# A change to a kernel

A Trainium2 kernel in Tile. Each change is traced through the code before it is run; then its result is given, and at the end why.

## The inputs

From the reference program:

~~~python
D_MODEL = 2048
BATCH = 1
SEQ = 256
DEPTH = 1
HEAD_DIM = 128
GRID_W = 64
Q_BLOCK = 128
A_Q_HEADS = 8
A_KV_HEADS = 2
A_GROUP = A_Q_HEADS // A_KV_HEADS
B_HEADS = 8
WIN_ROWS_MAX = 8
WIN_COLS = 16
A_WIDTH = A_Q_HEADS * HEAD_DIM
B_WIDTH = B_HEADS * HEAD_DIM
MIX_WIDTH = A_WIDTH + B_WIDTH
A_KV_WIDTH = A_KV_HEADS * HEAD_DIM
IN_WIDTH = A_WIDTH + 2 * A_KV_WIDTH + 3 * B_WIDTH
D_FF = 4 * D_MODEL
PLE_DIM = 256
ROPE_THETA = 10000.0
ROPE_AXIS_DIM = HEAD_DIM // 2
NORM_EPS = 1e-6
CTX_LEN = 256
D_CONV = D_MODEL // 2
CONV_WIDTH = 31
CONV_PAD = (CONV_WIDTH - 1) // 2
D_HGRN = D_MODEL // 2
HGRN_HEAD_DIM = 128
HGRN_HEADS = D_HGRN // HGRN_HEAD_DIM
HGRN_CHUNK = 64
D_FF_2 = 4 * D_MODEL
N_MOD = 6
EPS = 1e-6
D_IN = 5 * D_HGRN + 2 * D_CONV + 2 * D_MODEL
_drawn_inputs = setup_inputs
def setup_inputs(seed=0):
    out = dict(first_inputs(seed))
    for name, value in second_inputs(seed + 1).items():
        if name != "x":
            out[name + "_2"] = value
    return out
def setup_inputs(seed=0):
    import zlib
    import numpy as np
    out = dict(_drawn_inputs(seed))
    spreads = {}
    factors = {'q_norm': 3.73,
     'k_norm': 3.203,
     'pre_ple_norm': 5.635,
     'ctx_2': 8.0,
     'c_ctx_2': 8.0,
     'b_mod_2': 3.637,
     'norm_pre_mix_2': 5.952,
     'norm_post_mix_2': 7.9,
     'norm_pre_mlp_2': 6.643,
     'norm_post_mlp_2': 7.849,
     'conv_dw_b_2': 64.0,
     'conv_ln_g_2': 64.0,
     'conv_ln_b_2': 200.0,
     'hgrn_lb_logits_2': 8.0,
     'hgrn_norm_g_2': 8.0}
    for name, (base, spread) in spreads.items():
        noise = np.random.default_rng([zlib.crc32(name.encode()), seed]).standard_normal(out[name].shape)
        drawn = base * np.exp(spread * noise) if base else spread * noise
        out[name] = __import__('jax').numpy.asarray(drawn.astype(out[name].dtype))
    for name, factor in factors.items():
        out[name] = (out[name] * factor).astype(out[name].dtype)
    return out
~~~

## The kernel

This version passes the check below. Parts that the changes do not touch are left out, as marked.

~~~python
import math
from collections import deque
from contextlib import ExitStack
import numpy as np
import concourse.bacc as bacc
import concourse.bass as bass
import concourse.tile as tile
from concourse import bass_utils, mybir
from concourse._compat import with_exitstack
F32 = mybir.dt.float32
F32R = mybir.dt.float32r
U8 = mybir.dt.uint8
AF = mybir.ActivationFunctionType
ALU = mybir.AluOpType
AX = mybir.AxisListType
P = 128
T = 256
D = 2048
KT = D // P
FF = 8192
NB = 512
HD = 128
EPS = 1e-6
SCALE = 1.0 / math.sqrt(HD)
NEG = -1.0e30
GRID_W = 64
CONV_W = 31
LOOK_DMA = 6
LOOK_SPLIT = 3
CREDIT = 1.4
VEC_A = 16
VEC_M = 102
VEC_C = 14
COLS = {}
def _col_layout():
    off = 0
    for name, n in (
        ("pre_mix_norm", 16), ("pre_mlp_norm", 16), ("pre_ple_norm", 16),
        ("norm_pre_mix_2", 16), ("norm_pre_mlp_2", 16), ("norm_post_mix_2", 16), ("norm_post_mlp_2", 16), ("c_2", 16), ("c_ctx_2", 16),
        ("b_mod_2", 96), ("conv_dw_b_2", 8), ("conv_ln_g_2", 8), ("conv_ln_b_2", 8),
        ("hgrn_norm_g_2", 8), ("hgrn_lb_logits_2", 32), ("conv_dw_w_2", 8 * CONV_W),
    ):
        COLS[name] = (off, n)
        off += n
    return off
NCOLS = _col_layout()
class Lhs:
    def __init__(self):
        self.parts, self.ready = {}, set()
    def put(self, k0, hi, lo):
        for i in range(hi.shape[1]):
            self.parts[k0 + i] = (hi[:, i], lo[:, i])
    def __getitem__(self, kt):
        return self.parts[kt]
class Unit:
    def __init__(self, mode, w, lhs, evac=None, kts=None, first=True, last=True, ps=None, pre=None,
                 half=None, tail=False):
        self.mode, self.w, self.lhs, self.evac = mode, w, lhs, evac
        self.kts = list(kts) if kts is not None else list(range(w.shape[0] // P))
        self.first, self.last, self.pre, self.half, self.tail = first, last, pre, half, tail
        self.ps = ps if ps is not None else {}
@with_exitstack
def tile_two_blocks(ctx: ExitStack, tc: tile.TileContext, a: dict):
    nc = tc.nc
    PS = bass.MemoryType.PSUM
    pool = lambda n, b, **kw: ctx.enter_context(tc.tile_pool(name=n, bufs=b, **kw))
    cp = pool("cp", 1)
    big = pool("big", 6)
    mid = pool("mid", 2)
# ... lines 70 to 74 left out
    rawp = pool("rawp", 6)
    hip = pool("hip", 4)
# ... lines 77 to 79 left out
    ctx.enter_context(tc.manual_schedule())
    act, dve, pool_e, pe = nc.scalar, nc.vector, nc.gpsimd, nc.tensor
    cnt = [0]
    def nm(s):
        cnt[0] += 1
        return f"{s}_{cnt[0]}"
    def slot(dt=F32):
        return big.tile([P, 4096], dt, tag="big", name=nm("big"))
    def slot8(dt=F32):
        return mid.tile([P, 2048], dt, tag="mid", name=nm("mid"))
    def t4(dt=F32):
        return tmp.tile([P, 1024], dt, tag="tmp", name=nm("tmp"))
    def t2():
        return t2p.tile([P, 512], F32, tag="t2", name=nm("t2"))
    def st(n):
        return stp.tile([P, 16], F32, tag="st", name=nm("st"))[:, 0:n]
    def bank():
        return msp.tile([P, 512], F32, tag="ms", name=nm("ms"))
    def lhs16(lhs):
        h, l = slot(F32R), slot(F32R)
        lhs.put(0, h.rearrange("p (k t) -> p k t", t=T), l.rearrange("p (k t) -> p k t", t=T))
        return lhs
    def lhs_pair(lhs, k0, t):
        s = t.rearrange("p (a k t) -> p a k t", a=2, t=T)
        lhs.put(k0, s[:, 0], s[:, 1])
        return s[:, 0], s[:, 1]
    def stt(out, in0, scalar, in1, op0=ALU.mult, op1=ALU.add):
        dve.scalar_tensor_tensor(out, in0, scalar, in1, op0=op0, op1=op1)
    def tt(out, in0, in1, op):
        dve.tensor_tensor(out=out, in0=in0, in1=in1, op=op)
    def ts(out, in0, s1, s2=None, op0=ALU.mult, op1=None):
        if op1 is None:
            dve.tensor_scalar(out, in0, s1, None, op0=op0)
        else:
            dve.tensor_scalar(out, in0, s1, s2, op0=op0, op1=op1)
    def actf(out, in_, func, **kw):
        act.activation(out=out, in_=in_, func=func, **kw)
    def f32(ap):
        return ap.bitcast(F32)
    cols = cp.tile([P, NCOLS], F32, name="cols")
    ident = cp.tile([P, P], F32, name="ident")
    ones = cp.tile([P, P], F32, name="ones")
    hmask = cp.tile([P, 14, 64], U8, name="hmask")
    nhalf = cp.tile([P, 1], F32, name="nhalf")
    modc = cp.tile([P, 128], F32, name="modc")
    silc = cp.tile([P, 32], F32, name="silc")
    lbt = cp.tile([P, 32], F32, name="lbt")
    sblk = cp.tile([P, 64], F32, name="sblk")
    def col(name, i=None):
        o, n = COLS[name]
        return cols[:, o:o + n] if i is None else cols[:, o + i:o + i + 1]
    lanes = {"a": deque(), "b": deque(), "c": deque()}
    credit = [0.0]
    def run_lane(k):
        q = lanes[k]
        if not q:
            return False
        try:
            credit[0] -= next(q[0]) or 0.0
        except StopIteration:
            q.popleft()
            return run_lane(k)
        return True
    def tick():
        credit[0] = max(min(credit[0] + CREDIT, CREDIT), -1.5)
        run_lane("a")
        for k in ("c", "b"):
            if credit[0] > 0:
                run_lane(k)
        n = 3 if len(vops) > 6 else 2
        while vops and n and (credit[0] > 0 or len(vops) > 4):
            vops.popleft()()
            credit[0] -= 0.67
            n -= 1
    def flush(ks="acb"):
        while any(run_lane(k) for k in ks):
            pass
    def need(lhs, kt):
        while kt not in lhs.ready:
            assert any(run_lane(k) for k in "acb"), "operand never made"
    def rms_pow(out, ss, n):
        tmpv = st(out.shape[1])
        ts(tmpv, ss, 1.0 / n, EPS, ALU.mult, ALU.add)
        pool_e.tensor_tensor(out=out, in0=tmpv, in1=nhalf.to_broadcast([P, out.shape[1]]), op=ALU.pow)
    def split_into(lhs, kt, src):
        hi, lo = lhs[kt]
        actf(hi, src, AF.Copy)
        tt(lo, src, f32(hi), ALU.subtract)
    def tr_block(src, b, lhs, s1, b1=None):
        for pr in range(2):
            pb = bank().rearrange("p (j t) -> p j t", j=2)
            for j in range(2):
                kt = 4 * b + 2 * pr + j
                for h in range(2):
                    pe.transpose(pb[:, j, h * P:(h + 1) * P], src[:, h, kt * P:(kt + 1) * P], ident)
            for j in range(2):
                kt = 4 * b + 2 * pr + j
                hi, lo = lhs[kt]
                if b1 is None:
                    actf(hi, pb[:, j], AF.Copy, scale=s1[:, kt:kt + 1])
                    stt(lo, pb[:, j], s1[:, kt:kt + 1], f32(hi), ALU.mult, ALU.subtract)
                else:
                    actf(hi, pb[:, j], AF.Identity, scale=s1[:, kt:kt + 1], bias=b1[:, kt:kt + 1])
                    y = t2()[:, 0:T]
                    if j == 0:
                        ts(y, pb[:, j], s1[:, kt:kt + 1], b1[:, kt:kt + 1], ALU.mult, ALU.add)
                    else:
                        actf(y, pb[:, j], AF.Identity, scale=s1[:, kt:kt + 1], bias=b1[:, kt:kt + 1])
                    tt(lo, y, f32(hi), ALU.subtract)
                lhs.ready.add(kt)
    nsl = lambda w, c0: w[:, c0:c0 + NB]
    subs = []
    def add(u):
        for i in range(0, len(u.kts), 2):
            subs.append((u, i, min(2, len(u.kts) - i)))
    raws, his, los = {}, {}, {}
    def emit_dma(i):
        u, k0, n = subs[i]
        raw = rawp.tile([P, 2, NB], F32, tag="raw", name=nm("raw"))
        r0 = u.kts[k0] * P
        nc.sync.dma_start(out=raw[:, 0:n], in_=u.w[r0:r0 + n * P, :].rearrange("(k p) n -> p k n", p=P))
        raws[i] = raw
    def emit_split(i):
        u, k0, n = subs[i]
        raw = raws.pop(i)
        hi = hip.tile([P, 2, NB], F32R, tag="whi", name=nm("whi"))
        lo = lop.tile([P, 2, NB], F32R, tag="wlo", name=nm("wlo"))
        actf(hi[:, 0:n], raw[:, 0:n], AF.Copy)
        tt(lo[:, 0:n], raw[:, 0:n], f32(hi[:, 0:n]), ALU.subtract)
        his[i], los[i] = hi, lo
    def emit_vec(i):
        u, k0, n = subs[i]
        u.evac(u, raws.pop(i), k0, n)
    def emit_mm(i):
        u, k0, n = subs[i]
        if k0 == 0:
            if u.pre is not None:
                u.pre()
            if u.first:
                u.ps["t"] = accp.tile([P, 1024], F32, tag="acc", name=nm("acc"))
        ps = u.ps["t"]
        held.append((his.pop(i), los.pop(i), [u.kts[k0 + j] for j in range(n)]))
        done = k0 + n == len(u.kts)
        tail = u.tail and k0 + 4 >= len(u.kts)
        if u.mode == "nat":
            for s in range(2):
                if s == 0:
                    nat_mm(u, ps, held[-1:], s)
                elif not tail:
                    nat_mm(u, ps, held, s)
                elif done:
                    u.half(ps, 0)
                    nat_mm(u, ps, held, s)
        else:
            hi, lo, kts = held[0]
            for j, kt in enumerate(kts):
                need(u.lhs, kt)
                xh, xl = u.lhs[kt]
                first, last = u.first and kt == u.kts[0], u.last and kt == u.kts[-1]
                for b in range(4):
                    o = ps[:, b * T:(b + 1) * T]
                    sl = slice(b * P, (b + 1) * P)
                    pe.matmul(o, lhsT=hi[:, j, sl], rhs=xh, start=first and b % 2 == 0, stop=False)
                    pe.matmul(o, lhsT=hi[:, j, sl], rhs=xl, start=False, stop=False)
                    pe.matmul(o, lhsT=lo[:, j, sl], rhs=xh, start=False, stop=last and b % 2 == 1)
        if not tail or done:
            held.clear()
        if done:
            credit[0] -= 1.2
            if u.half is not None:
                if not tail:
                    u.half(ps, 0)
                u.half(ps, 1)
            elif u.evac is not None:
                u.evac(ps)
    held = []
    def nat_mm(u, ps, parts, s):
        o = ps[:, s * NB:(s + 1) * NB]
        sl = slice(s * P, (s + 1) * P)
        for hi, lo, kts in parts:
            for j, kt in enumerate(kts):
                need(u.lhs, kt)
                xh, xl = u.lhs[kt]
                first, last = u.first and kt == u.kts[0], u.last and kt == u.kts[-1]
                pe.matmul(o, lhsT=xh[:, sl], rhs=hi[:, j], start=first, stop=False)
                pe.matmul(o, lhsT=xh[:, sl], rhs=lo[:, j], start=False, stop=False)
                pe.matmul(o, lhsT=xl[:, sl], rhs=hi[:, j], start=False, stop=last)
    rows = lambda ap: ap.rearrange("(s p) d -> p s d", p=P)
    H = {"x": slot().rearrange("p (s d) -> p s d", s=2), "dram": a["x"][0]}
    h, xin = H["x"], rows(a["x"][0])
    def spill():
        H["dram"] = drp.tile([T, D], F32, name=nm("xs"))
        pool_e.dma_start(out=rows(H["dram"]), in_=H["x"])
    def reload():
        H["x"] = slot().rearrange("p (s d) -> p s d", s=2)
        pool_e.dma_start(out=H["x"], in_=rows(H["dram"]))
    nc.sync.dma_start(out=ident, in_=a["ident"])
    nc.scalar.dma_start(out=cols, in_=a["cols"])
    def load_x(b):
        nc.sync.dma_start(out=h[:, :, b * NB:(b + 1) * NB], in_=xin[:, :, b * NB:(b + 1) * NB])
    dve.memset(ones, 1.0)
    dve.memset(nhalf, -0.5)
    lhs_in = lhs16(Lhs())
    def rowtile(dst, src, n):
        pool_e.dma_start(out=dst, in_=src.rearrange("(o n) -> o n", o=1).to_broadcast([P, n]))
    rstd0 = cp.tile([P, 2], F32, name="rstd0")
    rstd1 = cp.tile([P, 2], F32, name="rstd1")
    att = slot()
    qaT = att[:, 0:2048].rearrange("p (h t) -> p h t", h=8)
    kaT = att[:, 2048:2560].rearrange("p (h t) -> p h t", h=2)
    va = att[:, 2560:3072].rearrange("p (s c) -> p s c", s=2)
    tabs = att[:, 3072:4096].rearrange("p (k s d) -> p k s d", k=4, s=2)
    def start_task():
        ss = st(8)
        for b in range(4):
            tr_block(h, b, lhs_in, col("pre_mix_norm"))
            yield 0.0
        for b in range(4):
            for s in range(2):
                actf(t2(), h[:, s, b * NB:(b + 1) * NB], AF.Square, accum_out=ss[:, s * 4 + b:s * 4 + b + 1])
            if b == 1:
                yield 0.0
        s2 = st(2)
        dve.tensor_reduce(out=s2, in_=ss.rearrange("p (s b) -> p s b", s=2), axis=AX.X, op=ALU.add)
        rms_pow(rstd0, s2, D)
        yield 0.0
    def prep_task():
        for _ in range(8):
            yield 0.0
        silu_c()
        yield 0.1
        lg = col("hgrn_lb_logits_2").rearrange("p (d l h) -> p d l h", d=2, l=2)
        mx, e0, e1 = st(16), st(16), st(16)
        v = lambda x: x.rearrange("p (d h) -> p d h", d=2)
        tt(v(mx), lg[:, :, 0], lg[:, :, 1], ALU.max)
        tt(v(e0), lg[:, :, 0], v(mx), ALU.subtract)
        tt(v(e1), lg[:, :, 1], v(mx), ALU.subtract)
        actf(e0, e0, AF.Exp)
        actf(e1, e1, AF.Exp)
        tt(e1, e1, e0, ALU.add)
        dve.reciprocal(out=e1, in_=e1)
        tt(lbt[:, 0:16], e0, e1, ALU.mult)
        ts(lbt[:, 16:32], lbt[:, 0:16], -1.0, 1.0, ALU.mult, ALU.add)
        yield 0.6
        hm = t4()[:, 0:896].rearrange("p (l t) -> p l t", l=14)
        pool_e.dma_start(out=hm, in_=a["hmask"])
        for _ in range(4):
            yield 0.0
        dve.tensor_copy(hmask, hm)
        yield 1.0
        cs = t2().rearrange("p (k s d) -> p k s d", k=2, s=2)
        pool_e.dma_start(out=cs, in_=a["rope"])
        gq = t2()
        pool_e.dma_start(out=gq, in_=a["qkn"].rearrange("(o k) d -> o (k d)", o=1).to_broadcast([P, 512]))
        gq = gq.rearrange("p (k o d) -> p k o d", k=4, o=1)
        for _ in range(4):
            yield 0.0
        for k in range(4):
            tt(tabs[:, k], cs[:, k % 2], gq[:, k].to_broadcast([P, 2, HD]), ALU.mult)
        S["tabs"] = True
        yield 1.5
    lanes["a"].append(start_task())
    lanes["b"].append(prep_task())
    mixT = lhs16(Lhs())
    def ev_scaled(dst, ps, rstd):
        for s in range(2):
            actf(dst[:, s], ps[:, s * NB:(s + 1) * NB], AF.Copy, scale=rstd[:, s:s + 1])
    def norm_rope_task(nat, c0, nh, tab, dstT, key):
        x = nat[:, :, c0:c0 + nh * HD].rearrange("p s (h d) -> p s h d", d=HD)
        rot = t4().rearrange("p (s c) -> p s c", s=2)[:, :, 0:nh * HD].rearrange("p s (h d) -> p s h d", d=HD)
        tt(rot, x, x, ALU.mult)
        ss, rs = st(2 * nh), st(2 * nh)
        dve.tensor_reduce(out=ss.rearrange("p (s h) -> p s h", s=2), in_=rot, axis=AX.X, op=ALU.add)
        rms_pow(rs, ss, HD)
        yield 2.4
        rsb = rs.rearrange("p (s h o) -> p s h o", s=2, o=1)
        while "tabs" not in S:
            yield 0.0
        for s in range(2):
            tt(x[:, s], x[:, s], rsb[:, s].to_broadcast([P, nh, HD]), ALU.mult)
        yield 1.2
        cg, sg = tabs[:, tab], tabs[:, tab + 1]
        for s in range(2):
            xv = x[:, s].rearrange("p h (r i d) -> p h r i d", r=2, i=2)
            rv = rot[:, s].rearrange("p h (r i d) -> p h r i d", r=2, i=2)
            sv = sg[:, s].rearrange("p (o r i d) -> p o r i d", o=1, r=2, i=2)
            for i in range(2):
                tt(rv[:, :, :, i], xv[:, :, :, 1 - i], sv[:, :, :, i].to_broadcast([P, nh, 2, 32]), ALU.mult)
        yield 1.4
        for s in range(2):
            tt(x[:, s], x[:, s], cg[:, s:s + 1].to_broadcast([P, nh, HD]), ALU.mult)
            tt(x[:, s], x[:, s], rot[:, s], ALU.add)
        yield 2.4
        yield from tr_heads(nat, c0, nh, dstT, key)
    def tr_heads(nat, c0, nh, dstT, key):
        yield 0.0
        for p0 in range(0, nh, 2):
            pb = bank().rearrange("p (j t) -> p j t", j=2)
            for j in range(2):
                for s in range(2):
                    c = c0 + (p0 + j) * HD
                    pe.transpose(pb[:, j, s * P:(s + 1) * P], nat[:, s, c:c + HD], ident)
            actf(dstT[:, p0:p0 + 2], pb, AF.Copy)
            if p0 + 2 >= nh:
                S[key] = True
            yield 0.0
    def heads_task(hs, keys):
        n = len(hs)
        pt, ptT = {}, {}
        while any(k not in S for k in keys):
            yield 0.0
        for i in range(n + 2):
            if i >= 2:
                kt, _, _, v, _ = hs[i - 2]
                po = bank()[:, 0:T]
                w = ptT.pop(i - 2)
                for ks in range(2):
                    pe.matmul(po, lhsT=v[:, ks], rhs=w[:, ks], start=ks == 0, stop=ks == 1)
                split_into(mixT, kt, po)
                mixT.ready.add(kt)
            if 1 <= i <= n:
                w = pt.pop(i - 1)
                pb = bank().rearrange("p (k t) -> p k t", k=2)
                for ks in range(2):
                    for s in range(2):
                        pe.transpose(pb[:, ks, s * P:(s + 1) * P], w[:, s, ks * P:(ks + 1) * P], ident)
                wT = t2().rearrange("p (k t) -> p k t", k=2)
                actf(wT, pb, AF.Copy)
                ptT[i - 1] = wT
            if i < n:
                kt, qT, kT, v, bias = hs[i]
                pb = bank().rearrange("p (s k) -> p s k", s=2)
                for s in range(2):
                    pe.matmul(pb[:, s], lhsT=qT[:, s * P:(s + 1) * P], rhs=kT, start=True, stop=True)
                w = t2().rearrange("p (s k) -> p s k", s=2)
                src, sc = pb, SCALE
                if bias is not None:
                    row = lambda z: z.rearrange("p s (r c) -> p (s r) c", c=GRID_W)
                    stt(row(w), row(pb), SCALE, row(bias)[:, :, ::-1], ALU.mult, ALU.add)
                    src, sc = w, 1.0
                mx, sm = st(2), st(2)
                dve.tensor_reduce(out=mx, in_=src, axis=AX.X, op=ALU.max)
                ts(mx, mx, -sc)
                for s in range(2):
                    actf(w[:, s], src[:, s], AF.Exp, scale=sc, bias=mx[:, s:s + 1], accum_out=sm[:, s:s + 1])
                dve.reciprocal(out=sm, in_=sm)
                for s in range(2):
                    ts(w[:, s], w[:, s], sm[:, s:s + 1])
                pt[i] = w
            yield 1.5 if bias is None else 2.1
        S["heads", hs[0][0]] = True
    nats = {}
    def ev_qa(u):
        def f(ps):
            nat = t4().rearrange("p (s c) -> p s c", s=2)
            ev_scaled(nat, ps, rstd0)
            lanes["c"].append(norm_rope_task(nat, 0, 4, 0, qaT[:, 4 * u:4 * u + 4], ("q", u)))
        return f
    def ev_kva(ps):
        nat = t4().rearrange("p (s c) -> p s c", s=2)
        ev_scaled(nat, ps, rstd0)
        dve.tensor_copy(va, nat[:, :, 256:512])
        lanes["c"].append(norm_rope_task(nat, 0, 2, 2, kaT, "ka"))
        lanes["b"].append(heads_task([(i, qaT[:, i], kaT[:, i // 4], va[:, :, (i // 4) * HD:(i // 4 + 1) * HD], None)
                                      for i in range(8)], [("q", 0), ("q", 1), "ka"]))
    grp = {}
    def ev_b(g, which):
        def f(ps):
            if which == 0:
                while g == 1 and ("heads", 0) not in S:
                    assert run_lane("c") or run_lane("b")
                s = slot()
                grp[g] = dict(q=s[:, 0:1024].rearrange("p (h t) -> p h t", h=4),
                              k=s[:, 1024:2048].rearrange("p (h t) -> p h t", h=4),
                              v=s[:, 2048:3072].rearrange("p (s c) -> p s c", s=2),
                              m=s[:, 3072:3584].rearrange("p (s k) -> p s k", s=2))
                b8 = slot8()
                grp[g]["b"] = b8.rearrange("p (h s k) -> p h s k", h=4, s=2)
                t = a["bias_flip"]
                bv = b8.rearrange("p (h s r c) -> p h s r c", h=4, s=2, r=4)
                for hh in range(4):
                    for s in range(2):
                        for rl in range(2):
                            src = bass.AP(t.tensor, t.offset + (4 * g + hh) * 465 + (7 - 2 * s - rl) * 31 + 15 - 63,
                                          [[1, 64], [31, 4], [1, 64]])
                            pool_e.dma_start(out=bv[rl * 64:rl * 64 + 64, hh, s], in_=src)
                pool_e.dma_start(out=grp[g]["m"], in_=a["wmask"])
            gd = grp[g]
            if which == 2:
                ev_scaled(gd["v"], ps, rstd0)
                for hh in range(4):
                    tt(gd["b"][:, hh], gd["b"][:, hh], gd["m"], ALU.add)
                lanes["b"].append(heads_task([(8 + 4 * g + i, gd["q"][:, i], gd["k"][:, i],
                                               gd["v"][:, :, i * HD:(i + 1) * HD], gd["b"][:, i]) for i in range(4)],
                                             [(g, 0), (g, 1)]))
                return
            nat = t4().rearrange("p (s c) -> p s c", s=2)
            ev_scaled(nat, ps, rstd0)
            lanes["c"].append(tr_heads(nat, 0, 4, gd["q" if which == 0 else "k"], (g, which)))
        return f
    w_o = a["w_o"][0]
    S = {}
    def new_mix():
        S["mix"] = slot().rearrange("p (s d) -> p s d", s=2)
        S["ss"] = st(8)
    def sq_gain(nb, s, src, after):
        actf(t2(), src, AF.Square, accum_out=S["ss"][:, s * 4 + nb:s * 4 + nb + 1])
        tt(S["blk"][nb][:, s], src, S["gain", nb], ALU.mult)
        if after is not None:
            after(s)
    def set_blocks(mix, last=None):
        S["blk"] = [mix[:, :, nb * NB:(nb + 1) * NB] for nb in range(4)]
        if last is not None:
            S["blk"][3] = last
    def ev_mix(nb, after=None):
        def f(ps, s):
            if nb == 0 and s == 0:
                new_mix()
                set_blocks(S["mix"])
            sq_gain(nb, s, ps[:, s * NB:(s + 1) * NB], after)
        return f
    def resid_rs(s, scale=None):
        s1, rs = st(1), st(1)
        dve.tensor_reduce(out=s1, in_=S["ss"][:, s * 4:s * 4 + 4], axis=AX.X, op=ALU.add)
        if scale is not None:
            q = st(1)
            tt(q, scale[:, s:s + 1], scale[:, s:s + 1], ALU.mult)
            tt(s1, s1, q, ALU.mult)
            tt(s1, s1, q, ALU.mult)
        rms_pow(rs, s1, D)
        if scale is not None:
            tt(rs, rs, q, ALU.mult)
        return rs
    def upd(rs, b, s, dst=None):
        x = H["x"][:, s, b * NB:(b + 1) * NB]
        stt(x if dst is None else dst, S["blk"][b][:, s], rs, x, ALU.mult, ALU.add)
    def after_resid(lhs, gcol, rstd_out, scale=None):
        def f(s):
            rs = resid_rs(s, scale)
            if s == 0:
                for b in range(4):
                    upd(rs, b, s)
            else:
                lhs16(lhs)
                upd(rs, 0, s)
                upd(rs, 1, s)
                lanes["a"].append(task(rs))
        def task(rs):
# ... lines 528 to 530 left out
            for b in range(4):
                tr_block(x, b, lhs, gcol)
                if b < 2:
                    upd(rs, b + 2, 1)
# ... lines 535 to 541 left out
        return f
    def after_mod(lhs, sc0, sh0, dst, gname, ahead=None, lane="a"):
        ss, rs2 = st(8), st(2)
        def sums(s, b):
            sl = slice(b * NB, (b + 1) * NB)
            actf(t2(), H["x"][:, s, sl], AF.Square, accum_out=ss[:, s * 4 + b:s * 4 + b + 1])
        def rstd(s):
            s1 = st(1)
            dve.tensor_reduce(out=s1, in_=ss[:, s * 4:s * 4 + 4], axis=AX.X, op=ALU.add)
            rms_pow(rs2[:, s:s + 1], s1, D)
        def scale(s, b):
            sl = slice(b * NB, (b + 1) * NB)
            ts(S["mix"][:, s, sl], H["x"][:, s, sl], rs2[:, s:s + 1])
        def f(s):
            if s == 0 and ahead is not None:
                ahead()
            rs = resid_rs(s)
            if s == 0:
                for b in range(4):
                    upd(rs, b, s)
            else:
                lhs16(lhs)
                lanes[lane].append(task(rs))
        def task(rs):
# ... lines 566 to 574 left out
            for b in range(4):
                scale(0, b)
            rstd(1)
            scale(1, 0)
            yield 2.2
            for b in range(4):
                if b < 3:
                    scale(1, b + 1)
                tr_block(S["mix"], b, lhs, dst, modc[:, sh0:sh0 + 16])
                yield 2.4
            spill()
            yield 0.0
        return f
    def load_row(src, nb):
        t = t2()
        rowtile(t, src[nb * NB:(nb + 1) * NB], NB)
        S["gain", nb] = t
    u_lhs = Lhs()
    psA, psB = {}, {}
    def mlp(w_up, w_dn, lhs, pre_last, after):
        chunks = {}
        dl = [Lhs() for _ in range(4)]
        def ev_up(c, u):
            def f(ps):
                if u == 0:
                    chunks[c] = lhs_pair(dl[c // 2], 8 * (c % 2), slot(F32R))
                hi, lo = (z[:, 4 * u:4 * u + 4] for z in chunks[c])
                r = t4()
                actf(r, ps, AF.Relu)
                actf(r, r, AF.Square)
                rv = r.rearrange("p (k t) -> p k t", t=T)
                actf(hi, rv, AF.Copy)
                tt(lo, rv, f32(hi), ALU.subtract)
                k0 = 8 * (c % 2) + 4 * u
                dl[c // 2].ready.update(range(k0, k0 + 4))
            return f
        def ev_dn(d, nb):
            def f(ps):
                if d == 0 and nb == 0:
                    new_mix()
                pv = ps.rearrange("p (s c) -> p s c", s=2)
                dst = S["mix"][:, :, nb * NB:(nb + 1) * NB]
                if d == 0:
                    actf(dst, pv, AF.Copy)
                else:
                    tt(dst, dst, pv, ALU.add)
            return f
        def ev_last(nb):
            def f(ps, s):
                if nb == 3 and s == 0:
                    set_blocks(S["mix"], t4().rearrange("p (s c) -> p s c", s=2))
                elif nb == 0 and s == 0:
                    set_blocks(S["mix"])
                dst = S["mix"][:, s, nb * NB:(nb + 1) * NB]
                tt(dst, dst, ps[:, s * NB:(s + 1) * NB], ALU.add)
                sq_gain(nb, s, dst, after if nb == 3 else None)
            return f
        def up(c):
            return [Unit("T", nsl(w_up, c * 1024 + u * NB), lhs, ev_up(c, u))
                    for u in range(2)]
        def down(d):
            wd = w_dn[d * 2048:(d + 1) * 2048, :]
            if d < 3:
                return [Unit("nat", nsl(wd, nb * NB), dl[d], ev_dn(d, nb)) for nb in range(4)]
            return [Unit("nat", nsl(wd, nb * NB), dl[d], pre=pre_last(nb), half=ev_last(nb), tail=nb == 3)
                    for nb in range(4)]
# ... lines 641 to 644 left out
    def ev_vec(blk, with_ctx, st_):
        def f(u, raw, k0, n):
            def op(j, kt, c):
                def g():
                    if kt == 0 and c == 0:
                        st_["acc"] = vap.tile([P, 1024], F32, tag="vacc", name=nm("vacc")).rearrange(
                            "p (c n) -> p c n", c=2)
                    acc = st_["acc"][:, c]
                    sc = silc[:, c * 16 + kt:c * 16 + kt + 1]
                    if kt == 0:
                        ts(acc, raw[:, j], sc)
                    else:
                        stt(acc, raw[:, j], sc, acc, ALU.mult, ALU.add)
                    if kt == 15 and c == int(with_ctx):
                        lanes["a"].append(finish_vec(blk, with_ctx, st_["acc"]))
# ... lines 660 to 667 left out
        for _ in range(3):
            yield 0.0
        pb = bank()
# ... lines 671 to 681 left out
    def gate_row_task(c0, nb):
        dg = t2()
        for j in range(4):
            ts(dg[:, j * P:(j + 1) * P], ident, modc[:, c0 + nb * 4 + j:c0 + nb * 4 + j + 1])
        S["gain", nb] = t2()
        yield 0.5
        yield 0.0
        pb = bank()
        for j in range(4):
            pe.matmul(pb[:, j * P:(j + 1) * P], lhsT=ones, rhs=dg[:, j * P:(j + 1) * P], start=True, stop=True)
        actf(S["gain", nb], pb, AF.Copy)
        yield 0.0
# ... lines 694 to 700 left out
    def add_mixed(units, n):
        steps = [(u, i, min(2, len(u.kts) - i)) for u in units for i in range(0, len(u.kts), 2)]
        done = 0
        for k, step in enumerate(steps):
            subs.append(step)
            while done < n * (k + 1) // len(steps):
                subs.append(vec_all.pop(0))
                done += 1
    def silu_c():
        cc = cols[:, COLS["c_2"][0]:COLS["c_2"][0] + 32]
        actf(silc, cc, AF.Sigmoid)
        tt(silc, silc, cc, ALU.mult)
# ... lines 713 to 731 left out
    rstd2 = cp.tile([P, 2], F32, name="rstd2")
    def before_ple(nb):
        def f():
            load_row(a["post_mlp_norm"][0], nb)
            if nb == 0:
                reload()
                lanes["b"].append(p_task())
        return f
    def before_gate(nb):
        def f():
            load_row(a["post_ple_norm"][0], nb)
            if nb == 0:
                lanes["b"].append(ctx_task())
        return f
# ... lines 746 to 752 left out
    E = {}
    def p_task():
        pn = t2().rearrange("p (s c) -> p s c", s=2)
        pool_e.dma_start(out=pn, in_=a["p"][0, 0].rearrange("(s p) c -> p s c", p=P))
        for _ in range(5):
# ... lines 758 to 760 left out
        pb = bank().rearrange("p (k t) -> p k t", k=2)
# ... lines 762 to 767 left out
    def ev_proj(nb):
        def f(ps):
            if nb == 0:
                E["e"] = slot().rearrange("p (s d) -> p s d", s=2)
            actf(E["e"][:, :, nb * NB:(nb + 1) * NB], ps.rearrange("p (s c) -> p s c", s=2), AF.Copy)
        return f
# ... lines 774 to 799 left out
    def mk_scale(dst, sc0, gname):
        stt(dst, modc[:, sc0:sc0 + 16], 1.0, col(gname), ALU.add, ALU.mult)
    def norm_mod_task(src, xn, lhs, s1, b1):
        ss, rs = st(8), st(2)
        for b in range(4):
# ... lines 805 to 817 left out
        for _ in range(3):
# ... lines 819 to 822 left out
    def ctx_task():
        cn = slot().rearrange("p (s d) -> p s d", s=2)
        pool_e.dma_start(out=cn, in_=a["ctx_2"][0].rearrange("(s p) d -> p s d", p=P))
        mk_scale(s_m, 16, "norm_pre_mix_2")
        mk_scale(s_c, 48, "norm_pre_mix_2")
        for _ in range(14):
            yield 0.0
        lhs16(c_lhs)
        yield from norm_mod_task(cn, cn, c_lhs, s_c, modc[:, 32:48])
        reload()
        S["ctx"] = True
    w2 = a["w_in_2"][0]
    S0 = {}
    C = {}
    def lb_col(d, hd):
        return lbt[:, d * 8 + hd:d * 8 + hd + 1], lbt[:, 16 + d * 8 + hd:16 + d * 8 + hd + 1]
    def forget(f, ps, d, g):
        actf(f, ps, AF.Sigmoid)
        for i in range(4):
            lb, omlb = lb_col(d, 4 * g + i)
            fi = f[:, i * T:(i + 1) * T]
            ts(fi, fi, omlb, lb, ALU.mult, ALU.add)
    def ctx_state_task(g, d, f):
        f3 = f.rearrange("p (h t) -> p h t", t=T)
        pr = t4()
# ... lines 848 to 867 left out
        pb = bank()
# ... lines 869 to 877 left out
    def ev_ctx(g, which):
        def f(ps):
            if which == 0:
                C[g] = t4().rearrange("p (s c) -> p s c", s=2)
                actf(C[g], ps.rearrange("p (s c) -> p s c", s=2), AF.Copy)
                return
            ft = t4()
            forget(ft, ps, which - 1, g)
            lanes["b"].append(ctx_state_task(g, which - 1, ft))
        return f
    ctx_units = [Unit("nat" if k == 0 else "T", nsl(w2, 1024 * k + NB * g), c_lhs, ev_ctx(g, k))
                 for g in range(2) for k in range(3)]
    def ctx_first():
        while "ctx" not in S:
            assert run_lane("b")
# ... lines 893 to 895 left out
    V = {}
    def cwt(b, j):
        o = COLS["conv_dw_w_2"][0] + b * CONV_W + j
        return cols[:, o:o + 1]
    def ev_cg(g):
        def f(ps):
            V["sig"] = t4()
            actf(V["sig"], ps, AF.Sigmoid)
        return f
# ... lines 905 to 919 left out
    def conv_h_task():
        co, pad = V["co"], V["pad"]
        for j in range(CONV_W):
            for b in range(4):
                o = co[:, b].rearrange("p (r c) -> p r c", c=64)
                src = pad[:, b, :, j:j + 64]
                if j == 0:
                    ts(o, src, cwt(b, j), col("conv_dw_b_2", b), ALU.mult, ALU.add)
                else:
                    stt(o, src, cwt(b, j), o, ALU.mult, ALU.add)
            yield 1.6
# ... lines 931 to 967 left out
        pr = bank()[:, 0:T]
# ... lines 969 to 989 left out
    R = {}
# ... lines 991 to 1011 left out
    def hgrn_task(g):
# ... lines 1013 to 1020 left out
        on = [f[:, 1, 512 * s:512 * s + 512].rearrange("p (h c) -> p h c", h=4) for s in range(2)]
# ... lines 1022 to 1045 left out
        while m < 128:
            nb_ = 64 // m
            pss = []
            for d in range(2):
                pb = bank()
                pbv = pb.rearrange("p (s h t) -> p s h t", s=2, h=4)
                K_, Q_ = (Kf, Qf) if d == 0 else (Kb, Qb)
                for s in range(2):
                    for i in range(4):
                        sl = slice(s * P, (s + 1) * P)
                        rhs = Q_[:, i, sl].rearrange("p (j o m) -> p j o m", o=2, m=m)[:, :, 1 - d]
                        pe.matmul(pbv[:, s, i].rearrange("p (j m) -> p j m", m=m), lhsT=K_[:, i, sl], rhs=rhs,
                                  start=True, stop=True)
                pss.append(pb)
            yield 0.0
# ... lines 1061 to 1082 left out
        for d in range(2):
            pb = bank().rearrange("p (h t) -> p h t", h=4)
            K_, Q_ = (Kf, Qf) if d == 0 else (Kb, Qb)
            ss_, tt_ = (slice(0, P), slice(P, T)) if d == 0 else (slice(P, T), slice(0, P))
            for i in range(4):
                pe.matmul(pb[:, i], lhsT=K_[:, i, ss_], rhs=Q_[:, i, tt_], start=True, stop=True)
            actf(xx[:, d], pb, AF.Copy)
        yield 0.0
        tt(Qf[:, :, P:T], Qf[:, :, P:T], cur[:, 0:4, 0:1].to_broadcast([P, 4, P]), ALU.mult)
# ... lines 1092 to 1094 left out
        for s in range(2):
            po = bank().rearrange("p (h c) -> p h c", h=4)
            for i in range(4):
                hh = 4 * g + i
                vs = slice(i * P, (i + 1) * P)
                sl = slice(s * P, (s + 1) * P)
                pe.matmul(po[:, i], lhsT=sc[:, s, i], rhs=v[:, s, vs], start=True, stop=False)
                pe.matmul(po[:, i], lhsT=xx[:, 1 - s, i], rhs=v[:, 1 - s, vs], start=False, stop=False)
                pe.matmul(po[:, i], lhsT=Qf[:, i, sl], rhs=s0[:, 0, hh], start=False, stop=False)
                pe.matmul(po[:, i], lhsT=Qb[:, i, sl], rhs=s0[:, 1, hh], start=False, stop=True)
            yield 0.0
            ss, rs = st(4), st(4)
            jk = t2().rearrange("p (h c) -> p h c", h=4)
            for i in range(4):
                actf(jk[:, i], po[:, i], AF.Square, accum_out=ss[:, i:i + 1])
            rms_pow(rs, ss, HD)
            for i in range(4):
                stt(on[s][:, i], po[:, i], rs[:, i:i + 1], r["g"][:, s, i], ALU.mult, ALU.mult)
            yield 1.0
        hh, hl = lhs_pair(hg_T, 4 * g, slot8(F32R))
        for s in range(2):
            pb = bank().rearrange("p (h t) -> p h t", h=4)
            for i in range(4):
                pe.transpose(pb[:, i], on[s][:, i], ident)
            for i in range(4):
                kt = 4 * g + i
                gc = col("hgrn_norm_g_2", kt)
                hi, lo = (z[:, i, s * P:(s + 1) * P] for z in (hh, hl))
                actf(hi, pb[:, i], AF.Copy, scale=gc)
                stt(lo, pb[:, i], gc, f32(hi), ALU.mult, ALU.subtract)
                if s == 1:
                    hg_T.ready.add(kt)
            yield 1.0
    col0 = dict(i=0, f=1024, b=2048, q=3072, g=4096)
    b2 = []
    def hg_units(g):
        return [Unit("nat" if k in "ig" else "T", nsl(w2, col0[k] + NB * g), x_lhs, ev_hg(g, k)) for k in "ifbgq"]
    def conv_units(g):
        return [Unit("T", nsl(w2, 6144 + NB * g), x_lhs, ev_cg(g)), Unit("T", nsl(w2, 5120 + NB * g), x_lhs, ev_cv(g))]
    b2 += conv_units(0) + conv_units(1) + hg_units(0) + hg_units(1)
    y_T = Lhs()
    M = {}
    def ev_sig(ps):
        M["sig"] = t4()
        actf(M["sig"], ps, AF.Sigmoid)
    def ev_pw(nb):
        def f(ps):
            if nb == 0:
                M["y"] = slot().rearrange("p (n c) -> p n c", n=4)
            tt(M["y"][:, nb], M["sig"], ps, ALU.mult)
        return f
    def ev_ho(nb):
        def f(ps):
            if nb == 0:
                M["T"] = [slot(F32R).rearrange("p (k t) -> p k t", t=T) for _ in range(2)]
                y_T.put(0, *M["T"])
            y = M["y"][:, nb]
            tt(M["sig"], M["sig"], ps, ALU.mult)
            tt(y, y, M["sig"], ALU.add)
            yv = y.rearrange("p (k t) -> p k t", t=T)
            hi, lo = (z[:, 4 * nb:4 * nb + 4] for z in M["T"])
            actf(hi, yv, AF.Copy)
            tt(lo, yv, f32(hi), ALU.subtract)
            y_T.ready.update(range(4 * nb, 4 * nb + 4))
        return f
    for nb in range(4):
# ... lines 1161 to 1168 left out
    def pre_out(nb):
        def f():
            lanes["a"].append(gate_row_task(96, nb))
            if nb == 0:
                reload()
        return f
    out_units = [Unit("nat", nsl(w_out, nb * NB), y_T, half=ev_mix(nb, after_wout if nb == 3 else None), tail=nb == 3,
                      pre=pre_out(nb)) for nb in range(4)]
    for u in b2[:14]:
        add(u)
    add_mixed(b2[14:], len(vec_all) - 32)
    for u in out_units:
        add(u)
    def pre_last2(nb):
        def f():
            lanes["a"].append(gate_row_task(112, nb))
            if nb == 0:
                reload()
        return f
    def after_mlp2(s):
        rs = resid_rs(s)
        ov = rows(a["out"][0])
        for b in range(4):
            sl = slice(b * NB, (b + 1) * NB)
            upd(rs, b, s, S["mix"][:, s, sl])
            if b % 2 == 1:
                sl = slice((b - 1) * NB, (b + 1) * NB)
                (nc.sync if b == 1 else nc.scalar).dma_start(out=ov[:, s, sl], in_=S["mix"][:, s, sl])
    mlp2 = mlp(a["mlp_w1_2"][0], a["mlp_w2_2"][0], m_lhs, pre_last2, after_mlp2)
    add_mixed(mlp2[:-8], 32)
    for u in mlp2[-8:]:
        add(u)
    prods = [i for i, sub in enumerate(subs) if sub[0].mode != "vec"]
    loaded = taken = 0
    def load_ahead():
        nonlocal loaded
        while loaded < min(taken + LOOK_DMA, len(subs)):
            if loaded < 8 and loaded % 2 == 0:
                load_x(loaded // 2)
            emit_dma(loaded)
            loaded += 1
    def take(end):
        nonlocal taken
        while taken <= end:
            (emit_vec if subs[taken][0].mode == "vec" else emit_split)(taken)
            taken += 1
            load_ahead()
    load_ahead()
    for k, i in enumerate(prods):
        if k == 0:
            run_lane("a")
            take(prods[0])
            run_lane("a")
        u = subs[i][0]
        if k and subs[prods[k - 1]][0].tail and not subs[prods[k - 1]][0] is u:
            need(u.lhs, u.kts[0])
        look = LOOK_SPLIT - int(u.tail and subs[i][1] + subs[i][2] == len(u.kts))
        take(prods[min(k + min(look, k + 1), len(prods) - 1)])
        emit_mm(i)
        tick()
    take(len(subs) - 1)
    flush()
def _consts():
    n_freq = 32
    t = np.arange(T)
    freqs = (np.float32(10000.0) ** (-np.arange(n_freq, dtype=np.float32) / np.float32(n_freq))).astype(np.float32)
    tab = np.zeros((P, 2, 2, HD), np.float32)
    for rc, pos in enumerate((t // GRID_W, t % GRID_W)):
        ang = (pos.astype(np.float32)[:, None] * freqs[None, :]).astype(np.float32)
        c = np.cos(ang.astype(np.float64)).astype(np.float32).reshape(2, P, n_freq).transpose(1, 0, 2)
        s = np.sin(ang.astype(np.float64)).astype(np.float32).reshape(2, P, n_freq).transpose(1, 0, 2)
        o = rc * 64
        tab[:, 0, :, o:o + 32] = c
        tab[:, 0, :, o + 32:o + 64] = c
        tab[:, 1, :, o:o + 32] = -s
        tab[:, 1, :, o + 32:o + 64] = s
    col = t % GRID_W
    c0 = np.clip(col - 8, 0, GRID_W - 16)
    inside = (col[None, :] >= c0[:, None]) & (col[None, :] < c0[:, None] + 16)
    inside = inside.reshape(T, 4, GRID_W)[:, :, ::-1].reshape(T, T)
    wmask = np.where(inside, np.float32(0.0), np.float32(NEG)).astype(np.float32)
    wmask = np.ascontiguousarray(wmask.reshape(2, P, T).transpose(1, 0, 2))
    hm = np.zeros((P, 14, 64), np.float32)
    s = np.arange(P)
    for lev in range(7):
# ... lines 1254 to 1257 left out
        hm[:, 2 * lev + 1] = (s[:, None] // m) == (2 * j + 1)[None, :]
    return dict(rope=tab, wmask=wmask, hmask=hm, ident=np.eye(P, dtype=np.float32))
_DIRECT = (
    "x", "p", "w_in", "w_o", "post_mix_norm", "w_up", "w_down", "post_mlp_norm", "w_ple_gate",
# ... lines 1262 to 1264 left out
def _layout(inputs):
    arrs = {n: np.ascontiguousarray(np.asarray(inputs[n])) for n in _DIRECT}
    parts = []
    for name in COLS:
# ... lines 1269 to 1273 left out
        parts.append(v)
    arrs["cols"] = np.ascontiguousarray(np.concatenate(parts, axis=1))
    q, k = np.asarray(inputs["q_norm"])[0], np.asarray(inputs["k_norm"])[0]
    sw = lambda v: v.reshape(2, 2, 32)[:, ::-1].reshape(HD)
# ... lines 1278 to 1281 left out
def build(nc, arrs):
    aps = {}
    for n, v in arrs.items():
        aps[n] = nc.dram_tensor(n, v.shape, mybir.dt.from_np(v.dtype), kind="ExternalInput").ap()
    aps["out"] = nc.dram_tensor("out", (1, T, D), F32, kind="ExternalOutput").ap()
    with tile.TileContext(nc) as tc:
        tile_two_blocks(tc, aps)
def kernel(**inputs):
    arrs = _layout(inputs)
    nc = bacc.Bacc("TRN2", target_bir_lowering=False, num_devices=1)
    build(nc, arrs)
    res = bass_utils.run_bass_kernel_spmd(nc, [arrs], core_ids=[0])
    return res.results[0]["out"]
~~~

## The check

Each version is built for the chip and then run in the instruction-level simulator with its race detector on. The run must end, and the outputs must be finite and agree with the reference within bounds. A version can fail by a data race, a semaphore race, a deadlock, NaN or inf, wrong values, a read of memory that it has not written, or a refusal by the build. The simulator fills memory that was never written with NaN and refuses most reads of bytes that still belong to an earlier tile. Tile gives a tile its slot at its first write; tiles of one tag take their slots in the order in which the code first writes them, while other ready work may be reordered; a deadlock over slots is found when the kernel is built. The race detector takes semaphore waits and drains, with what follows from them, as order. Queue order serves between TensorE's matmuls and transposes, except in the row-tile case below; on another engine it does not order a compute instruction's write after an earlier compute instruction's read, whatever the distance. It also counts as data races, when nothing orders them, two engines on one PSUM bank and 32-partition quadrant, reads included; two matmuls from different row tiles of one tiling mode into one bank and quadrant; and two Pool instructions in which different Q7 cores both read or both write the same 16 partitions, the cores being counted from each operand's start partition. A wait on an engine's compute instruction covers its earlier compute instructions. Most reads of SBUF or PSUM bytes last written under another tensor's name are refused, padding included.

## Change 1, to the kernel above

~~~diff
--- before.py
+++ after.py
@@ -28,6 +28,8 @@
 LOOK_DMA = 6
 LOOK_SPLIT = 3
 CREDIT = 1.4
+TAIL = 3
+WARM = 6
 VEC_A = 16
 VEC_M = 102
 VEC_C = 14
@@ -120,6 +122,7 @@
     ident = cp.tile([P, P], F32, name="ident")
     ones = cp.tile([P, P], F32, name="ones")
     hmask = cp.tile([P, 14, 64], U8, name="hmask")
+    gain0 = cp.tile([P, 16], F32, name="gain0")
     nhalf = cp.tile([P, 1], F32, name="nhalf")
     modc = cp.tile([P, 128], F32, name="modc")
     silc = cp.tile([P, 32], F32, name="silc")
@@ -166,27 +169,29 @@
         actf(hi, src, AF.Copy)
         tt(lo, src, f32(hi), ALU.subtract)
     def tr_block(src, b, lhs, s1, b1=None):
-        for pr in range(2):
-            pb = bank().rearrange("p (j t) -> p j t", j=2)
-            for j in range(2):
-                kt = 4 * b + 2 * pr + j
-                for h in range(2):
-                    pe.transpose(pb[:, j, h * P:(h + 1) * P], src[:, h, kt * P:(kt + 1) * P], ident)
-            for j in range(2):
-                kt = 4 * b + 2 * pr + j
-                hi, lo = lhs[kt]
-                if b1 is None:
-                    actf(hi, pb[:, j], AF.Copy, scale=s1[:, kt:kt + 1])
-                    stt(lo, pb[:, j], s1[:, kt:kt + 1], f32(hi), ALU.mult, ALU.subtract)
+        for pr in range(2 * b, 2 * b + 2):
+            tr_pair(src, pr, lhs, s1, b1)
+    def tr_pair(src, pr, lhs, s1, b1=None):
+        pb = bank().rearrange("p (j t) -> p j t", j=2)
+        for j in range(2):
+            kt = 2 * pr + j
+            for h in range(2):
+                pe.transpose(pb[:, j, h * P:(h + 1) * P], src[:, h, kt * P:(kt + 1) * P], ident)
+        for j in range(2):
+            kt = 2 * pr + j
+            hi, lo = lhs[kt]
+            if b1 is None:
+                actf(hi, pb[:, j], AF.Copy, scale=s1[:, kt:kt + 1])
+                stt(lo, pb[:, j], s1[:, kt:kt + 1], f32(hi), ALU.mult, ALU.subtract)
+            else:
+                actf(hi, pb[:, j], AF.Identity, scale=s1[:, kt:kt + 1], bias=b1[:, kt:kt + 1])
+                y = t2()[:, 0:T]
+                if j == 0:
+                    ts(y, pb[:, j], s1[:, kt:kt + 1], b1[:, kt:kt + 1], ALU.mult, ALU.add)
                 else:
-                    actf(hi, pb[:, j], AF.Identity, scale=s1[:, kt:kt + 1], bias=b1[:, kt:kt + 1])
-                    y = t2()[:, 0:T]
-                    if j == 0:
-                        ts(y, pb[:, j], s1[:, kt:kt + 1], b1[:, kt:kt + 1], ALU.mult, ALU.add)
-                    else:
-                        actf(y, pb[:, j], AF.Identity, scale=s1[:, kt:kt + 1], bias=b1[:, kt:kt + 1])
-                    tt(lo, y, f32(hi), ALU.subtract)
-                lhs.ready.add(kt)
+                    actf(y, pb[:, j], AF.Identity, scale=s1[:, kt:kt + 1], bias=b1[:, kt:kt + 1])
+                tt(lo, y, f32(hi), ALU.subtract)
+            lhs.ready.add(kt)
     nsl = lambda w, c0: w[:, c0:c0 + NB]
     subs = []
     def add(u):
@@ -220,7 +225,7 @@
         ps = u.ps["t"]
         held.append((his.pop(i), los.pop(i), [u.kts[k0 + j] for j in range(n)]))
         done = k0 + n == len(u.kts)
-        tail = u.tail and k0 + 4 >= len(u.kts)
+        tail = u.tail and k0 + 2 * TAIL >= len(u.kts)
         if u.mode == "nat":
             for s in range(2):
                 if s == 0:
@@ -273,11 +278,15 @@
     def reload():
         H["x"] = slot().rearrange("p (s d) -> p s d", s=2)
         pool_e.dma_start(out=H["x"], in_=rows(H["dram"]))
-    nc.sync.dma_start(out=ident, in_=a["ident"])
-    nc.scalar.dma_start(out=cols, in_=a["cols"])
     def load_x(b):
-        nc.sync.dma_start(out=h[:, :, b * NB:(b + 1) * NB], in_=xin[:, :, b * NB:(b + 1) * NB])
+        sl = slice(b * T, (b + 1) * T)
+        nc.sync.dma_start(out=h[:, :, sl], in_=xin[:, :, sl])
+    nc.scalar.dma_start(out=ident, in_=a["ident"])
+    nc.scalar.dma_start(out=gain0, in_=a["cols"][:, 0:16])
     dve.memset(ones, 1.0)
+    warm = bank()
+    for i in range(WARM):
+        pe.matmul(warm[:, 0:P], lhsT=ones, rhs=ones, start=True, stop=True)
     dve.memset(nhalf, -0.5)
     lhs_in = lhs16(Lhs())
     def rowtile(dst, src, n):
@@ -291,20 +300,24 @@
     tabs = att[:, 3072:4096].rearrange("p (k s d) -> p k s d", k=4, s=2)
     def start_task():
         ss = st(8)
-        for b in range(4):
-            tr_block(h, b, lhs_in, col("pre_mix_norm"))
-            yield 0.0
-        for b in range(4):
+        def squares(b):
             for s in range(2):
                 actf(t2(), h[:, s, b * NB:(b + 1) * NB], AF.Square, accum_out=ss[:, s * 4 + b:s * 4 + b + 1])
-            if b == 1:
-                yield 0.0
+        for pr in range(8):
+            tr_pair(h, pr, lhs_in, gain0)
+            if pr == 3:
+                nc.scalar.dma_start(out=cols, in_=a["cols"])
+            if pr > 2 and pr % 2 == 1:
+                squares(pr // 2 - 1)
+            yield 0.0
+        squares(3)
         s2 = st(2)
         dve.tensor_reduce(out=s2, in_=ss.rearrange("p (s b) -> p s b", s=2), axis=AX.X, op=ALU.add)
         rms_pow(rstd0, s2, D)
+        S["rstd0"] = True
         yield 0.0
     def prep_task():
-        for _ in range(8):
+        for _ in range(14):
             yield 0.0
         silu_c()
         yield 0.1
@@ -342,6 +355,8 @@
     lanes["b"].append(prep_task())
     mixT = lhs16(Lhs())
     def ev_scaled(dst, ps, rstd):
+        while "rstd0" not in S:
+            assert run_lane("a")
         for s in range(2):
             actf(dst[:, s], ps[:, s * NB:(s + 1) * NB], AF.Copy, scale=rstd[:, s:s + 1])
     def norm_rope_task(nat, c0, nh, tab, dstT, key):
@@ -462,8 +477,8 @@
                         for rl in range(2):
                             src = bass.AP(t.tensor, t.offset + (4 * g + hh) * 465 + (7 - 2 * s - rl) * 31 + 15 - 63,
                                           [[1, 64], [31, 4], [1, 64]])
-                            pool_e.dma_start(out=bv[rl * 64:rl * 64 + 64, hh, s], in_=src)
-                pool_e.dma_start(out=grp[g]["m"], in_=a["wmask"])
+                            nc.sync.dma_start(out=bv[rl * 64:rl * 64 + 64, hh, s], in_=src)
+                nc.sync.dma_start(out=grp[g]["m"], in_=a["wmask"])
             gd = grp[g]
             if which == 2:
                 ev_scaled(gd["v"], ps, rstd0)
@@ -1203,8 +1218,8 @@
     def load_ahead():
         nonlocal loaded
         while loaded < min(taken + LOOK_DMA, len(subs)):
-            if loaded < 8 and loaded % 2 == 0:
-                load_x(loaded // 2)
+            if loaded < 8:
+                load_x(loaded)
             emit_dma(loaded)
             loaded += 1
     def take(end):
@@ -1222,7 +1237,9 @@
         u = subs[i][0]
         if k and subs[prods[k - 1]][0].tail and not subs[prods[k - 1]][0] is u:
             need(u.lhs, u.kts[0])
-        look = LOOK_SPLIT - int(u.tail and subs[i][1] + subs[i][2] == len(u.kts))
+        look = LOOK_SPLIT
+        if u.tail:
+            look -= max(0, TAIL - (len(u.kts) - subs[i][1]) // 2)
         take(prods[min(k + min(look, k + 1), len(prods) - 1)])
         emit_mm(i)
         tick()
~~~

### Trace

1. Hunks in order.
- Constants `TAIL = 3`, `WARM = 6`.
- New SBUF tile `gain0` [P,16] F32 in `cp`, 64 bytes per partition.
- `tr_block` is split; `tr_pair(src, pr, …)` handles column tiles 2pr and 2pr+1, with one `bank()` per pair.
- `tail` begins at `k0 + 6 >= len(u.kts)`; `held`, `whi` and `wlo` are touched.
- `load_x(b)` moves 256 columns; `ident` and `gain0` load from the ACT queue; six warm matmuls go into a `ms` bank.
- `start_task` runs by pairs, loads `cols` at `pr == 3`, interleaves the squares and sets `S["rstd0"]`.
- `prep_task` waits 14 yields instead of 8.
- `ev_scaled` forces lane a until `rstd0` exists.
- The bias and mask DMAs move from Pool to SP.
- `load_ahead` calls `load_x(loaded)` for the first 8 subs.
- `look` shrinks over the tail.

2. `gain0`. `out=gain0, in_=a["cols"][:, 0:16]`: `_col_layout` puts `pre_mix_norm` at offset 0 with 16 columns. `tr_pair` reads `s1[:, kt:kt + 1]` with kt from 0 to 15, in bounds. The DMA is traced before any lane runs, so the reads follow the write. Closed.

3. `tr_pair`. Old kt was `4*b + 2*pr + j`. The new `tr_block` passes pr = 2b and 2b+1, so kt = 4b, 4b+1, then 4b+2, 4b+3: the same tiles. `lhs.ready.add(kt)` sits inside the j loop as before, and the `b1` arm keeps its j==0/else split. Same values.

4. Is x loaded before each transpose? The first `load_ahead()` has taken = 0 and issues `load_x` 0 to 5. `run_lane("a")` runs pair 0. `take(prods[0])` makes taken = 1, so `load_x(6)`; the second `run_lane("a")` runs pair 1. With k = 0, `min(look, 1)` = 1, so the next prod is taken and `load_x(7)` follows. Pair 2 runs in tick 0 and pair 7 in tick 5. Any vec sub among the first ones only advances `loaded` further. Each pair's 256 columns are therefore written earlier in the trace. Squares: pr=3 reads columns 0:512, pr=5 512:1024, pr=7 1024:1536, then `squares(3)` the rest. `ss` gets all eight columns before `tensor_reduce`. Closed.

5. `rstd0`. Tick 6 resumes after pair 7 and writes it; unit 0 evacuates at k=7, so the loop in `ev_scaled` finds the key. Were lane a behind, `run_lane("a")` would advance it. Callers are evacuations inside `emit_mm`, not a running generator of lane a, so there is no re-entry. `S = {}` is bound before any lane runs. Closed.

6. `cols` is now loaded at pair 3, in tick 1. The printed early reader is `prep_task` through `silu_c`, now lane-b run 15. Order of trace is write then read.

7. `silc` is written six lane-b runs later. Could a vec op read it first? `ev_vec` reads `silc[:, …]` in `g`. Where the first `VEC_A` subs stand among the units is in the omitted lines, so their first read cannot be placed. In the old code the first write was at run 9, near k=9; now it is near k=15. No printed line puts a vec sub that early; this remains the least certain place.

8. Do the later tables hold too many `tmp` tiles? Lane b skips k=7 because `norm_rope_task` yields 2.4; after that run j falls at about k=j. If the units go qa0, qa1, kva, b0 (the order itself is omitted), `tabs` comes at k=26 instead of k=20.
- New at k=23: nat0, rot0, nat1, nat2, four tiles. `hm` was written at 17 and copied at 21.
- k=27 to 29 finish rot0. At k=31, nat0 is not yet transposed, plus nat1, nat2, nat3: four.
- nat0's last transposes fall at k=32; rot1 starts at 33 with nat1, nat2, nat3: four.
- At k=39, rot1 has gone (36): nat1, nat2, nat3, nat4, four.
- Old at k=31: nat1, rot1, nat2, nat3, four; at k=39: nat2, rot2, nat3, nat4, four.

The peak is not raised under that order, so a slot cycle does not follow.

9. Warm matmuls. `ones` is F32 in SBUF, set by the memset just above; the same tile is a `lhsT` in `gate_row_task`. 128 fp32 columns fit one bank. All six use `start=True`, and TensorE order serves their repeated writes. Nobody reads `warm`, so no value depends on it, and its slot frees after the last matmul. Legal.

10. Tail with 3 subs, 16 kts. k0=10: (16-10)//2 = 3, look 3, splits live are 10, 12, 14 and next 0: four. k0=12: look 2, the same last sub. k0=14: look 1, the same. `held` keeps 10, 12, 14, so four `whi` tiles are live and `hip` has 4. The `lop` count is omitted, but ordinary steps with look 3 also keep four alive. At done, `held.clear()` releases them before the next unit takes three more: four again.

Accumulation: s=0 uses `held[-1:]` each sub and stops at kt=15 in sub 14; s=1 then runs kt 10 to 15 over `held`, stopping at 15. Its `start` came at kt=0. Each half is its own 2 KiB bank (512 fp32 columns), so by the Trainium skill's PSUM page one group's start does not clear the other's bits, and `u.half(ps, 0)` reads a bank other than the one TensorE writes. Right sums and no bank conflict.

11. Could taking three prods at once starve raw slots? `load_ahead` has six loaded beyond `taken` before that take, and raw has 6 slots. `out_units` and `mlp2[-8:]` are added without vec subs, so few vec raws stay pending. The printed part shows no cycle.

12. Bias DMAs on SP. Shapes and F32 dtypes are unchanged, with no cast or accumulate, so HWDGE is legal by the Trainium skill's DMA page. Would SP stall forever on a slot? For g=1 the code first runs lanes until `("heads", 0)` is in `S`, so attention A's last reads of `att` are already traced; the raw loads they depend on stand earlier on SP. g=0 can take a free or released `big` slot: x has no read after `squares(3)`. `mid` has 2 slots for the two b8 tiles. The `tt` that adds `m` is traced later and waits on DMA completion, which Tile inserts. No cycle.

13. Space. `gain0` adds 64 bytes; several pool sizes are omitted, so no total can be formed. Growth is small.

14. Weighing. No printed line yields a fault. The riskiest new access is the vec read of `silc` after the longer wait, with its placement out of sight; next is the deferred s=1 half, closed by the look formula holding four splits. The forecast is that the version passes, with a read of unwritten `silc` or a slot cycle as the remaining risks.

Verdict before the run: it passes the check (chance of passing: 76 in 100).

### Result

The version passed the check.

## Why change 1 passed

A near version deadlocked:

~~~text
DeadlockException: Deadlock detected!
Tile whi_551_2879 (needed by I-2881, InstActivation from kernel.py::118) is waiting for a slot of tag 'whi' of pool 'hip' (bufs=4); all of that tag's slots are held by whi_538_2807, whi_541_2827, whi_544_2845, whi_548_2865.
Tile raw_550_2869 (needed by I-2870, InstDMACopy from kernel.py::205) is waiting for a slot of tag 'raw' of pool 'rawp' (bufs=6); all of that tag's slots are held by raw_531_2768, raw_537_2791, raw_540_2811, raw_543_2831, raw_546_2849, raw_547_2863.
If the tiles on a line above must be live at the same time, raise bufs= for their tag or give some of them another tag.
  line 1302, in kernel: build(nc, arrs)
[cut]
~~~

From that version to this one:

~~~diff
--- before.py
+++ after.py
@@ -301,16 +301,19 @@
     def start_task():
         ss = st(8)
+        def squares(b):
+            for s in range(2):
+                actf(t2(), h[:, s, b * NB:(b + 1) * NB], AF.Square, accum_out=ss[:, s * 4 + b:s * 4 + b + 1])
         for pr in range(8):
             tr_pair(h, pr, lhs_in, gain0)
             if pr == 3:
                 nc.scalar.dma_start(out=cols, in_=a["cols"])
-            yield 0.0
-        for b in range(4):
-            for s in range(2):
-                actf(t2(), h[:, s, b * NB:(b + 1) * NB], AF.Square, accum_out=ss[:, s * 4 + b:s * 4 + b + 1])
-            yield 0.0
+            if pr > 2 and pr % 2 == 1:
+                squares(pr // 2 - 1)
+            yield 0.0
+        squares(3)
         s2 = st(2)
         dve.tensor_reduce(out=s2, in_=ss.rearrange("p (s b) -> p s b", s=2), axis=AX.X, op=ALU.add)
         rms_pow(rstd0, s2, D)
+        S["rstd0"] = True
         yield 0.0
     def prep_task():
@@ -353,4 +356,6 @@
     mixT = lhs16(Lhs())
     def ev_scaled(dst, ps, rstd):
+        while "rstd0" not in S:
+            assert run_lane("a")
         for s in range(2):
             actf(dst[:, s], ps[:, s * NB:(s + 1) * NB], AF.Copy, scale=rstd[:, s:s + 1])
@@ -1233,5 +1238,7 @@
         if k and subs[prods[k - 1]][0].tail and not subs[prods[k - 1]][0] is u:
             need(u.lhs, u.kts[0])
-        look = LOOK_SPLIT - int(u.tail and subs[i][1] + subs[i][2] == len(u.kts))
+        look = LOOK_SPLIT
+        if u.tail:
+            look -= max(0, TAIL - (len(u.kts) - subs[i][1]) // 2)
         take(prods[min(k + min(look, k + 1), len(prods) - 1)])
         emit_mm(i)
~~~

The easiest place to break is the tail window. With `TAIL = 3` and 16 k-tiles, `tail` covers k0 = 10, 12 and 14. `held` then keeps all three splits until `done`, because their s=1 matmuls are issued only there. `hip` has 4 slots of `whi`.

The passing line is `look -= max(0, TAIL - (len(u.kts) - subs[i][1]) // 2)`. It gives look 3, 2 and 1, so every take in the tail stops at the next unit's first sub. Live splits are 10, 12, 14 and next 0, which is four.

The near version subtracted only at the last sub. At k0 = 12 look stayed 3, so `take` split next 2 while 10 was still in `held`: five. The message shows this shape: `whi_551` waits, with exactly four holders, 538, 541, 544 and 548. Which k-tiles these are is likely, not named. `raw_550` is likely the follow-on: all six raw slots are held, and the reads that would free them likely stand behind the blocked split.

The fifth split precedes, in the code, the matmuls that free the first slot. The printed part of the message does not name the edge that closes the cycle. The rule is the code's buffer count plus the message. The original kernel held only 12 and 14, so its look 3 at k0 = 12 fitted four.

On a chip. No chip run of this version is shown, and a pass in the simulator leaves that open.

The trace in hindsight. The forecast was right. Step 10 decided it: it computed look 3, 2, 1 and four live `whi` tiles, and the near run's five-tile demand supports that count. Step 8 assumed the unit order, step 7 could not place the first read of `silc`, and step 12's "x has no read after `squares(3)`" rests on left-out lines, since `upd` reads `H["x"]` and a reload before it is not printed. The pass settles for the simulator the doubts over `silc`, the `tmp` slots and the SP bias loads. Step 11's raw starvation did occur in the near version, likely as a consequence of the blocked split; it did not occur here.

To carry over. When a change keeps operand tiles for a later second pass, count at each step the held tiles plus the look-ahead tiles against the tag's bufs, and shrink the look-ahead from the step where the held count starts to add.
